# A change to a kernel

A Trainium2 kernel in raw Bass. Each change is traced through the code before it is run; then its result is given, and at the end why.

## The inputs

From the reference program:

~~~python
D_MODEL = 2048
BATCH = 1
SEQ = 256
DEPTH = 1
ATT_HEAD_DIM = 128
ATT_HEADS = D_MODEL // ATT_HEAD_DIM
ATT_KV_HEADS = ATT_HEADS // 4
ATT_GROUP = ATT_HEADS // ATT_KV_HEADS
WINDOW = 128
BLOCK = 128
ROPE_THETA = 10000.0
RWKV_HEAD_DIM = 64
RWKV_HEADS = D_MODEL // RWKV_HEAD_DIM
RWKV_DIM = RWKV_HEADS * RWKV_HEAD_DIM
DECAY_LORA = max(32, int(round(1.8 * D_MODEL ** 0.5 / 32)) * 32)
ICLR_LORA = max(32, int(round(1.8 * D_MODEL ** 0.5 / 32)) * 32)
GATE_LORA = max(32, int(round(0.6 * D_MODEL ** 0.8 / 32)) * 32)
D_FF = 4 * D_MODEL
NORM_EPS = 1e-6
GN_EPS = 64e-5
MASK_VALUE = -1e30
Q_COLS = ATT_HEADS * ATT_HEAD_DIM
KV_COLS = ATT_KV_HEADS * ATT_HEAD_DIM
SHIFT_SIZES = [RWKV_DIM, RWKV_DIM, RWKV_DIM, DECAY_LORA, DECAY_LORA, ICLR_LORA, ICLR_LORA, GATE_LORA]
SHIFT_COLS = sum(SHIFT_SIZES)
IN_SIZES = [Q_COLS, KV_COLS, KV_COLS, SHIFT_COLS, D_MODEL, D_MODEL]
IN_COLS = sum(IN_SIZES)
kernel_name = 'hybrid_swa_rwkv7_sandwich_block'
def setup_inputs(seed: int = 0) -> dict:
    key = jax.random.key(seed)
    ks = jax.random.split(key, 26)
    f32 = jnp.float32
    nrm = lambda k, shape, scale: scale * jax.random.normal(k, shape, f32)
    gain = lambda k: 1.0 + 0.05 * jax.random.normal(k, (DEPTH, D_MODEL), f32)
    return {
        'x': jax.random.normal(ks[0], (BATCH, SEQ, D_MODEL), f32),
        'norm_pre_mix': gain(ks[1]),
        'w_in': nrm(ks[2], (DEPTH, D_MODEL, IN_COLS), D_MODEL ** -0.5),
        'mu_shift': jax.random.uniform(ks[3], (DEPTH, SHIFT_COLS), f32),
        'attn_sink': nrm(ks[4], (DEPTH, ATT_HEADS), 0.5),
        'w0_fwd': jax.random.uniform(ks[5], (DEPTH, RWKV_DIM), f32, -4.0, 0.5),
        'w_up_fwd': nrm(ks[6], (DEPTH, DECAY_LORA, RWKV_DIM), 0.1),
        'w0_bwd': jax.random.uniform(ks[7], (DEPTH, RWKV_DIM), f32, -4.0, 0.5),
        'w_up_bwd': nrm(ks[8], (DEPTH, DECAY_LORA, RWKV_DIM), 0.1),
        'a0_fwd': nrm(ks[9], (DEPTH, RWKV_DIM), 0.1),
        'a_up_fwd': nrm(ks[10], (DEPTH, ICLR_LORA, RWKV_DIM), 0.1),
        'a0_bwd': nrm(ks[11], (DEPTH, RWKV_DIM), 0.1),
        'a_up_bwd': nrm(ks[12], (DEPTH, ICLR_LORA, RWKV_DIM), 0.1),
        'g_up': nrm(ks[13], (DEPTH, GATE_LORA, RWKV_DIM), GATE_LORA ** -0.5),
        'k_k': 0.85 + nrm(ks[14], (DEPTH, RWKV_DIM), 0.05),
        'k_a': 1.0 + nrm(ks[15], (DEPTH, RWKV_DIM), 0.05),
        'r_k': nrm(ks[16], (DEPTH, RWKV_DIM), 0.1),
        'ln_x_gain': gain(ks[17]),
        'ln_x_bias': nrm(ks[18], (DEPTH, RWKV_DIM), 0.01),
        'w_out': nrm(ks[19], (DEPTH, D_MODEL, D_MODEL), D_MODEL ** -0.5),
        'norm_post_mix': gain(ks[20]),
        'norm_pre_ffn': gain(ks[21]),
        'w_ffn_up': nrm(ks[22], (DEPTH, D_MODEL, D_FF), D_MODEL ** -0.5),
        'w_ffn_down': nrm(ks[23], (DEPTH, D_FF, D_MODEL), D_FF ** -0.5),
        'norm_post_ffn': gain(ks[24]),
    }
def setup_inputs(seed=0):
    import zlib
    import numpy as np
    out = dict(_drawn_inputs(seed))
    spreads = {}
    factors = {'attn_sink': 8.0, 'a0_fwd': 2.713, 'a0_bwd': 2.847, 'k_k': 3.049, 'ln_x_bias': 8.0}
    for name, (base, spread) in spreads.items():
        noise = np.random.default_rng([zlib.crc32(name.encode()), seed]).standard_normal(out[name].shape)
        drawn = base * np.exp(spread * noise) if base else spread * noise
        out[name] = __import__('jax').numpy.asarray(drawn.astype(out[name].dtype))
    for name, factor in factors.items():
        out[name] = (out[name] * factor).astype(out[name].dtype)
    return out
~~~

## The kernel

This version passes the check below. Parts that the changes do not touch are left out, as marked.

~~~python
from contextlib import ExitStack
import numpy as np
import concourse.bass as bass
from concourse import mybir
D = 2048
T = 256
P = 128
KT = D // P
HD = 128
KVH = 4
GRP = 4
PAIRS = D // P
# ... lines 13 to 26 left out
C_ID, C_GM, C_CENT, C_HALF, C_SEL = 0, 128, 640, 768, 896
# ... lines 28 to 33 left out
    def __init__(self, sem, per=1, base=0):
        self.sem, self.per, self.base = sem, per, base
    def n(self, count):
        return self.base + count
# ... lines 38 to 75 left out
def block_kernel(nc, I, cst_d, csa_d, lm_d, out_d):
# ... lines 77 to 80 left out
    with ctx:
# ... lines 82 to 94 left out
        small = sb("small", [P, 64])
        cells = sb("cells", [P, 8])
        epsh = sb("epsh", [P, 4])
        diag = sb("diag", [P, 2, P])
        ident = cst[:, C_ID:C_ID + P]
        centred, ones_half, hsel = cst[:, C_CENT:C_CENT + P], cst[:, C_HALF:C_HALF + P], cst[:, C_SEL:C_SEL + 2]
        PB = [ctx.enter_context(nc.psum_tensor(f"bank{b}", [P, 512], f32)) for b in range(8)]
# ... lines 102 to 111 left out
        xtok = sb("xtok", [P, 2, D], stack=att)
# ... lines 113 to 177 left out
        acc = sb("acc", [P, 2, D], stack=ffn)
        hres = sb("hres", [P, 2, D], stack=ffn)
# ... lines 180 to 190 left out
        for name, per in dict(
            ld_x=1, ld_c=1, ld_c2=1, ld_p=1, n_sq=8, n_st=2, n_pow=1, x_n=2, x_tp=1, x_hi=1, x_lo=1, prm_ms=1,
# ... lines 193 to 202 left out
            mg_hi=1, mg_lo=1, mg_last=1, x_free=1, part=1, p_ev=1, p_add=1, o_pl=1, o_cp=1, ld_h=1, ld_g=1, m_h=1,
            h_sc=1, h_tp=1, h_hi=1, h_lo=1, up_re=8, up_sq=8, up_hi=8, up_lo=8, dn_acc=4, f_g=1, f_last=1, f_o=1, ld_g2=1, done=1,
# ... lines 205 to 212 left out
        U_OUT = U_RW + 4 * PAIRS
        U_FF = U_OUT + 16
# ... lines 215 to 232 left out
        def kept(b, n):
            return acc[:, b, 512 * n:512 * n + 512]
        block = ctx.enter_context(nc.Block())
        @block.sync
        def _(sp):
            def load(u_static, u_count, src, n=P, style="B"):
# ... lines 239 to 245 left out
                sp.dma_start(dst, src).then_inc(raw_full[slot].sem, 16)
# ... lines 247 to 250 left out
            for b in range(2):
                sp.dma_start(xtok[:, b, :], I["x"][0][P * b:P * b + P, :]).then_inc(s["ld_x"].sem, 16)
# ... lines 253 to 314 left out
            with sp.Fori(0, FCH, 1) as i:
                for j in range(8):
                    load(U_FF + j, 16 * i + U_FF + j, w_up[:, bass.ds(P * j + 1024 * i, P)].rearrange("(k p) c -> p k c", p=P))
                for j in range(8):
                    nblk, kc = j // 2, j % 2
                    load(U_FF + 8 + j, 16 * i + U_FF + 8 + j,
                         w_dn[bass.ds(512 * kc + 1024 * i, 512), 512 * nblk:512 * nblk + 512].rearrange("(k p) c -> p k c", p=P), style="A")
            sp.wait_ge(s["m_h"].sem, s["m_h"].n(8))
            sp.dma_start(gain[:], I["norm_post_ffn"].partition_broadcast(P)[:, 0, :]).then_inc(s["ld_g2"].sem, 16)
            for b in range(2):
                for half in range(2):
                    sp.wait_ge(s["f_o"].sem, s["f_o"].n(2 * b + half + 1))
                    hs = slice(1024 * half, 1024 * half + 1024)
                    sp.dma_start(out_d[0][b * P:(b + 1) * P, hs], acc[:, b, hs]).then_inc(s["done"].sem, 16)
            sp.wait_ge(s["done"].sem, s["done"].n(64))
        @block.scalar
        def _(act):
# ... lines 332 to 347 left out
            for b in range(2):
                for q in range(4):
                    c = 4 * b + q
                    A.activation(squares_out[:, 512 * c:512 * c + 512], xtok[:, b, 512 * q:512 * q + 512], ACT.Square,
                                 accum_out=small[:, c:c + 1]).then_inc(s["n_sq"].sem, 1)
            def hi_parts(turned, hi, banks, col, k0=0, k1=KT):
                for k in range(k0, k1):
                    act.wait_ge(s[turned].sem, k // 2 + 1)
                    A.activation(xT[:, k, 0, :], banks[(k // 2) % 4][:, T * (k % 2):T * (k % 2) + T], ACT.Copy,
# ... lines 357 to 419 left out
            hi_parts("x_tp", "x_hi", PB[2:6], 80, 0, 8)
            cut_attention(1)
            hi_parts("x_tp", "x_hi", PB[2:6], 80, 8, KT)
# ... lines 423 to 596 left out
                             bias=pB[:, bass.ds(64 + i, 1)]).then_inc(s["y2"].sem, 1)
            for j in range(3):
                dense(j, 0)
                cut_pair(j, 0)
            squares(0)
            dense(3, 0)
            cut_pair(3, 0)
            key_parts(0)
            for j in range(6):
                low_rank(j)
                if j == 2:
                    decays(0)
                    decays_exp(0)
            dense(0, 1)
            act.wait_ge(s["vtp"].sem, s["vtp"].at(0))
            A.activation(Vt[:].rearrange("p a b -> p (a b)"), PB[2][:, T:2 * T], ACT.Copy).then_inc(s["vts"].sem, 1)
            cut_pair(0, 1)
            gate_up(0)
            dense(1, 1)
            cut_pair(1, 1)
            plain(0, 0)
            with act.Fori(0, PAIRS - 2, 1) as i:
                pair(i, i + 1, i + 1, i + 2)
            pair(PAIRS - 2, PAIRS - 1, PAIRS - 1, PAIRS)
            pair(PAIRS - 1, None, PAIRS, PAIRS + 1)
            cut_hi(U_OUT + 8, U_OUT + 8)
            act.wait_ge(s["y5"].sem, s["y5"].n(16))
            merged_hi(15, 16)
            act.dma_start(gain[:], I["norm_post_mix"].partition_broadcast(P)[:, 0, :]).then_inc(s["ld_g"].sem, 16)
            act.dma_start(hres[:], I["x"][0].rearrange("(b p) c -> p b c", p=P)).then_inc(s["ld_h"].sem, 16)
            cut_hi(U_OUT + 9, U_OUT + 9)
            for b in range(2):
                keep_part(1, b)
            for u in range(U_OUT + 10, U_OUT + 14):
                cut_hi(u, u)
            def squares_of(n):
                for b in range(2):
                    if n < 2:
                        act.wait_ge(s["p_add"].sem, s["p_add"].n(2 * n + b + 1))
                        src = kept(b, n)
                    else:
                        act.wait_ge(w_used.sem, w_used.n(U_OUT + 13 + n))
                        src = out_banks(n, 3)[b][:, :]
                    A.activation(junk[:, 2 * n + b, :], src, ACT.Square, accum_out=small[:, 16 + 4 * b + n:17 + 4 * b + n])\
                        .then_inc(s["n_sq"].sem, 1)
            for n in range(3):
                cut_hi(U_OUT + 14 + n, U_OUT + 14 + n)
                squares_of(n)
            squares_of(3)
            cut_hi(U_FF + 1, U_FF + 1)
            def sumsq(src, norm, b, q, scale=1.0):
                col = 16 * norm + 4 * b + q
# ... lines 649 to 656 stand in the diff
                slot = u_static % 4
                act.wait_ge(raw_full[slot].sem, raw_full[slot].n(raw_count(u_static) + (u - u_static) * 4))
                act.wait_ge(w_used.sem, w_used.n(u - 1))
                A.activation(whi[:, u_static % 2, 0:1024], raw[:, slot, 0:1024], ACT.Copy).then_inc(w_hi.sem, 1)
            def chunk(i, last):
                for j in range(16):
                    u = U_FF + j
                    if j < 8:
                        act.wait_ge(w_used.sem, w_used.n(16 * i + u + 1))
                        act.wait_ge(s["up_sq"].sem, s["up_sq"].at(i, j - 1) if j else s["up_sq"].before(i))
                        A.activation(fa[:, j % 2, :], PB[u % 2][:, 0:T], ACT.Relu).then_inc(s["up_re"].sem, 1)
                    if not (last and j >= 14):
                        cut_first(u + 2, 16 * i + u + 2)
                    if j < 8:
                        act.wait_ge(s["up_sq"].sem, s["up_sq"].at(i, j + 1))
                        A.activation(ft[:, j, 0, :], fs[:, j % 2, :], ACT.Copy).then_inc(s["up_hi"].sem, 1)
                    if not (last and j >= 14):
                        cut_hi(u + 2, 16 * i + u + 2, 1)
                    if last and j < 8:
                        act.wait_ge(s["m_h"].sem, s["m_h"].n(8))
                        act.wait_ge(s["n_sq"].sem, s["n_sq"].before(2))
                        sumsq(hres, 2, j // 4, j % 4)
                    if last and j in (11, 13, 15):
                        n = (j - 11) // 2
                        act.wait_ge(s["dn_acc"].sem, s["dn_acc"].at(i, n + 1))
                        for b in range(2):
                            sumsq_last(b, n)
            with act.Fori(0, FCH - 1, 1) as i:
                chunk(i, False)
            chunk(FCH - 1, True)
            for b in range(2):
                act.wait_ge(s["f_last"].sem, s["f_last"].n(b + 1))
                sumsq_last(b, 3)
        @block.vector
        def _(dve):
            V = nc.vector
            def cut_lo(u_static, u, half=None):
                dve.wait_ge(w_hi.sem, w_hi.n(2 * u + (1 if half == 0 else 2)))
                part = {None: slice(0, 2048), 0: slice(0, 1024), 1: slice(1024, 2048)}[half]
                x = V.tensor_tensor(wlo[:, u_static % 2, part], raw[:, u_static % 4, part], whi[:, u_static % 2, part].bitcast(f32),
                                    ALU.subtract)
                if half != 0:
                    x.then_inc(w_lo.sem, 1)
            def rstd(col, norm, eps=EPS):
                dve.wait_ge(s["n_sq"].sem, s["n_sq"].at(norm))
                V.tensor_reduce(small[:, col + 8:col + 10], small[:, col:col + 8].rearrange("p (b q) -> p b q", b=2), AX.X, ALU.add)\
                    .then_inc(s["n_st"].sem, 1)
                dve.wait_ge(s["n_st"].sem, s["n_st"].at(norm, 1))
                V.tensor_scalar(small[:, col + 10:col + 12], small[:, col + 8:col + 10], 1.0 / D, eps, ALU.mult, ALU.add)\
                    .then_inc(s["n_st"].sem, 1)
            V.memset(prow[:], 0.0).then_inc(s["prm_ms"].sem, 1)
            V.memset(epsh[:], -0.5).then_inc(s["exp_ms"].sem, 1)
# ... lines 709 to 714 left out
            def diagonals(norm, col, name):
                dve.wait_ge(s["n_pow"].sem, s["n_pow"].at(norm))
                for b in range(2):
                    V.tensor_scalar(diag[:, b, :], ident, small[:, col + 12 + b:col + 13 + b], None, ALU.mult).then_inc(s[name].sem, 1)
            def lo_parts(hi, lo, banks, col, k0=0, k1=KT):
                for k in range(k0, k1):
                    if k % 2 == 0:
                        dve.wait_ge(s[hi].sem, k + 2)
                    V.scalar_tensor_tensor(xT[:, k, 1, :], banks[(k // 2) % 4][:, T * (k % 2):T * (k % 2) + T], pB[:, col + k:col + k + 1],
                                           xT[:, k, 0, :].bitcast(f32), ALU.mult, ALU.subtract).then_inc(s[lo].sem, 1)
            diagonals(0, 0, "x_n")
            cut_lo(0, 0)
            lo_parts("x_hi", "x_lo", PB[2:6], 80, 0, 8)
            cut_lo(1, 1)
            lo_parts("x_hi", "x_lo", PB[2:6], 80, 8, KT)
# ... lines 730 to 839 left out
            class Prep:
# ... lines 841 to 868 left out
                def products(self, d):
                    w = self.w
                    w("decs", d + 1)
                    for tb in range(2):
                        src = dec[d][:, P * tb:P * tb + P]
                        if d == 0:
                            x = V.tensor_tensor_scan(Pd[0][:, tb, 1:P + 1], src, zero[:], P0SCALE, ALU.mult, ALU.add)
                        else:
                            x = V.tensor_tensor_scan(Pd[1][:, tb, 0:P][:, ::-1], src[:, ::-1], zero[:], P0SCALE, ALU.mult, ALU.add)
# ... lines 878 to 1097 left out
                cut_lo(u, u)
            def add_part(n):
                dve.wait_ge(w_used.sem, w_used.n(U_OUT + 13 + n))
                dve.wait_ge(s["p_ev"].sem, s["p_ev"].n(2 * n + 2))
                for b in range(2):
                    V.tensor_tensor(kept(b, n), kept(b, n), out_banks(n, 3)[b][:, :], ALU.add).then_inc(s["p_add"].sem, 1)
            def scaled(n):
                for b in range(2):
                    dve.wait_ge(s["n_sq"].sem, s["n_sq"].n(8 + 2 * n + b + 1))
                    x = V.tensor_tensor(kept(b, n), out_banks(n, 3)[b][:, :], gain[:, 512 * n:512 * n + 512], ALU.mult)
                x.then_inc(s["o_cp"].sem, 1)
            dve.wait_ge(s["ld_g"].sem, s["ld_g"].n(16))
            for n in range(2):
                add_part(n)
                cut_lo(U_OUT + 14 + n, U_OUT + 14 + n)
            cut_lo(U_FF, U_FF)
            scaled(2)
            scaled(3)
            rstd(16, 1, 4 * EPS)
            dve.wait_ge(s["n_pow"].sem, s["n_pow"].at(1))
            dve.wait_ge(s["ld_h"].sem, s["ld_h"].n(16))
            dve.wait_ge(s["o_cp"].sem, s["o_cp"].n(2))
            dve.wait_ge(s["o_pl"].sem, s["o_pl"].n(4))
            for q in range(4):
                for b in range(2):
                    hs = slice(512 * q, 512 * q + 512)
                    V.scalar_tensor_tensor(hres[:, b, hs], acc[:, b, hs], small[:, 28 + b:29 + b], hres[:, b, hs], ALU.mult, ALU.add)\
                        .then_inc(s["m_h"].sem, 1)
            lo_parts("h_hi", "h_lo", PB[4:8], 96, 0, 8)
            cut_lo(U_FF + 1, U_FF + 1)
            lo_parts("h_hi", "h_lo", PB[4:8], 96, 8, KT)
            def chunk(i, last, first=False):
                for j in range(16):
                    u = U_FF + j
                    if j < 8:
                        dve.wait_ge(s["up_re"].sem, s["up_re"].at(i, j + 1))
                        V.tensor_tensor(fs[:, j % 2, :], fa[:, j % 2, :], fa[:, j % 2, :], ALU.mult).then_inc(s["up_sq"].sem, 1)
                    if not (last and j >= 14):
                        dve.wait_ge(w_hi.sem, w_hi.n(2 * (16 * i + u) + 5))
                        V.tensor_tensor(wlo[:, u % 2, 0:1024], raw[:, (u + 2) % 4, 0:1024], whi[:, u % 2, 0:1024].bitcast(f32), ALU.subtract)
                    if j < 8:
                        dve.wait_ge(s["up_sq"].sem, s["up_sq"].at(i, j + 1))
                        dve.wait_ge(s["up_hi"].sem, s["up_hi"].at(i, j + 1))
                        V.tensor_tensor(ft[:, j, 1, :], fs[:, j % 2, :], ft[:, j, 0, :].bitcast(f32), ALU.subtract).then_inc(s["up_lo"].sem, 1)
                    if not (last and j >= 14):
                        dve.wait_ge(w_hi.sem, w_hi.n(2 * (16 * i + u) + 6))
                        V.tensor_tensor(wlo[:, u % 2, 1024:], raw[:, (u + 2) % 4, 1024:], whi[:, u % 2, 1024:].bitcast(f32), ALU.subtract)\
                            .then_inc(w_lo.sem, 1)
                    if j % 2 == 1 and j > 8:
                        n = (j - 9) // 2
                        if last and n == 0:
                            rstd(32, 2)
                            dve.wait_ge(s["n_st"].sem, s["n_st"].at(2))
                            V.reciprocal(small[:, 44:46], small[:, 42:44]).then_inc(s["h_sc"].sem, 1)
                        dve.wait_ge(w_used.sem, w_used.n(16 * i + u + 1))
                        for b in range(2):
                            bank = PB[2 + 2 * (n % 3) + b][:, :]
                            if first:
                                x = V.tensor_copy(kept(b, n), bank)
                            else:
                                x = V.tensor_tensor(kept(b, n), kept(b, n), bank, ALU.add)
                            if last and n == 3:
                                x.then_inc(s["f_last"].sem, 1)
                        if not (last and n == 3):
                            x.then_inc(s["dn_acc"].sem, 1)
            chunk(0, False, True)
            with dve.Fori(0, FCH - 2, 1) as i:
                chunk(i + 1, False)
            chunk(FCH - 1, True)
            dve.wait_ge(s["ld_g2"].sem, s["ld_g2"].n(16))
            for b in range(2):
                dve.wait_ge(s["f_last"].sem, s["f_last"].n(b + 1))
                x = V.tensor_tensor(fin[:, b, :], kept(b, 3), gain[:, 1536:], ALU.mult)
# ... lines 1171 to 1179 stand in the diff
            for b in range(2):
                finished(acc[:, b, 0:1024], acc[:, b, 0:1024], b, 0, 1024).then_inc(s["f_o"].sem, 1)
                finished(acc[:, b, 1024:1536], acc[:, b, 1024:1536], b, 1024, 1536)
                finished(acc[:, b, 1536:], fin[:, b, :], b, 1536, D).then_inc(s["f_o"].sem, 1)
        @block.gpsimd
        def _(pool):
            Gp = nc.gpsimd
            def power(norm, col):
                pool.wait_ge(s["n_st"].sem, s["n_st"].at(norm))
                Gp.tensor_tensor(small[:, col + 12:col + 14], small[:, col + 10:col + 12], epsh[:, 0:2], ALU.pow).then_inc(s["n_pow"].sem, 1)
            pool.wait_ge(s["exp_ms"].sem, s["exp_ms"].n(1))
            power(0, 0)
            pool.wait_ge(s["ld_c2"].sem, s["ld_c2"].n(32))
            Gp.memset(raw4[:], 0.0).then_inc(s["zr"].sem, 1)
            Gp.memset(lact[:], 0.0).then_inc(s["zr"].sem, 1)
            Gp.memset(zero[:], 0.0).then_inc(s["zr"].sem, 1)
            Gp.memset(Pd[0][:, :, 0:1], P0SCALE).then_inc(s["zr"].sem, 1)
            Gp.memset(Pd[1][:, :, P:P + 1], P0SCALE).then_inc(s["zr"].sem, 1)
            pool.wait_ge(s["prm_ev"].sem, s["prm_ev"].n(3))
            Gp.tensor_scalar(der[:, 0:64], pA[:, 48:112], 0.5, None, ALU.mult).then_inc(s["drv"].sem, 1)
            Gp.tensor_scalar(der[:, 64:80], pB[:, 16:32], 0.5, None, ALU.mult).then_inc(s["drv"].sem, 1)
            Gp.tensor_scalar(der[:, 80:96], pB[:, 16:32], -0.5, 1.0, ALU.mult, ALU.add).then_inc(s["drv"].sem, 1)
            Gp.tensor_scalar(der[:, 96:112], pB[:, 0:16], -1.0, None, ALU.mult).then_inc(s["drv"].sem, 1)
            pool.wait_ge(s["x_tp"].sem, s["x_tp"].n(8))
            for d in range(2):
                Gp.memset(G[:, :, d, :, :], 0.0).then_inc(s["zr"].sem, 1)
            pool.wait_ge(s["ld_c"].sem, s["ld_c"].n(16))
            pool.wait_ge(s["zr"].sem, s["zr"].n(7))
            for d in range(2):
                Gp.tensor_copy(G[:, 0, d, :, :], ident.unsqueeze(1).to_broadcast([P, 4, P])).then_inc(s["drv"].sem, 1)
            blocks = lambda t: t.rearrange("p (a b) -> p a b", a=2)
            def prep(n):
                w = lambda name, k=None: pool.wait_ge(s[name].sem, s[name].at(n, k))
                w("ssm")
                Gp.tensor_tensor(st[:, 4:8], st[:, 0:4], epsh[:, 0:4], ALU.pow).then_inc(s["rs"].sem, 1)
                incl = (Pd[0][:, :, 1:P + 1], Pd[1][:, :, 0:P])
                excl = (Pd[0][:, :, 0:P], Pd[1][:, :, 1:P + 1])
                pool.wait_ge(s["asc"].sem, s["asc"].before(n))
                for d in range(2):
                    w("scan", d + 1)
                    Gp.tensor_tensor(blocks(AR[d][:, 1, :]), blocks(sh[:, 0, :]), incl[d], ALU.mult)
                w("nkk")
                for d in range(2):
                    Gp.tensor_tensor(blocks(AR[d][:, 0, :]), blocks(kk[:]), excl[d], ALU.mult).then_inc(s["ar"].sem, 1)
                w("km2", 2)
                w("ss")
                Gp.tensor_tensor(nb[:, 1, :], km[0][:], km[1][:], ALU.add).then_inc(s["kbs"].sem, 1)
                w("kbs")
                w("rkd")
                Gp.tensor_tensor(rk[:], rk[:], nb[:, 1, :], ALU.mult).then_inc(s["t2"].sem, 1)
            def merged_lo(g, k0, k1):
                pool.wait_ge(s["mg_hi"].sem, s["mg_hi"].n(g + 1))
# ... lines 1232 to 1265 left out
                if isinstance(i, int) and i == PAIRS - 2:
                    merged_lo(2, 8, 12)
                w("vars")
                Gp.tensor_tensor(st[:, 4:8], st[:, 0:4], epsh[:, 0:4], ALU.pow).then_inc(s["vpow"].sem, 1)
            prep(0)
            with pool.Fori(0, PAIRS - 2, 1) as i:
                pair(i, i + 1)
            pair(PAIRS - 2, PAIRS - 1)
            pair(PAIRS - 1, None)
            pool.wait_ge(s["ld_g"].sem, s["ld_g"].n(16))
            for n in range(2):
                for b in range(2):
                    pool.wait_ge(s["n_sq"].sem, s["n_sq"].n(8 + 2 * n + b + 1))
                    Gp.tensor_tensor(kept(b, n), kept(b, n), gain[:, 512 * n:512 * n + 512], ALU.mult).then_inc(s["o_pl"].sem, 1)
            power(1, 16)
            pool.wait_ge(s["ld_g2"].sem, s["ld_g2"].n(16))
            for n in range(3):
                for b in range(2):
                    pool.wait_ge(s["n_sq"].sem, s["n_sq"].n(24 + 2 * n + b + 1))
                    Gp.tensor_tensor(kept(b, n), kept(b, n), gain[:, 512 * n:512 * n + 512], ALU.mult).then_inc(s["f_g"].sem, 1)
            power(3, 48)
        @block.tensor
        def _(pe):
            M = nc.tensor.matmul
            def unit_b(u_static, u, k0=0, k1=KT):
                if k0 == 0:
                    pe.wait_ge(w_lo.sem, w_lo.n(u + 1))
                bank = PB[u_static % 2]
                hi, lo = whi[:, u_static % 2, :], wlo[:, u_static % 2, :]
                for k in range(k0, k1):
                    h, l = hi[:, P * k:P * k + P], lo[:, P * k:P * k + P]
                    M(bank[:, 0:T], h, xT[:, k, 0, :], start=k == 0, stop=False)
                    M(bank[:, 0:T], h, xT[:, k, 1, :], start=False, stop=False)
                    x = M(bank[:, 0:T], l, xT[:, k, 0, :], start=False, stop=k == KT - 1)
                if k1 == KT:
                    x.then_inc(w_used.sem, 1)
            def unit_a(u_static, u, act_tiles, banks, first, last, done=None):
                pe.wait_ge(w_lo.sem, w_lo.n(u + 1))
                hi, lo = whi[:, u_static % 2, :], wlo[:, u_static % 2, :]
                for k in range(4):
                    t = act_tiles[k]
                    for b in range(2):
                        ah, al = t[:, 0, P * b:P * b + P], t[:, 1, P * b:P * b + P]
                        wh, wl = hi[:, 512 * k:512 * k + 512], lo[:, 512 * k:512 * k + 512]
                        f, e = first and k == 0, last and k == 3
                        M(banks[b][:, :], ah, wh, start=f, stop=False)
                        M(banks[b][:, :], ah, wl, start=False, stop=False)
                        x = M(banks[b][:, :], al, wh, start=False, stop=e)
                x.then_inc(w_used.sem, 1)
                return x
            pe.wait_ge(s["ld_c"].sem, s["ld_c"].n(16))
# ... lines 1317 to 1323 stand in the diff
                    if k2 >= 4:
                        pe.wait_ge(s[free].sem, 2 * (k2 - 3))
# ... lines 1326 to 1332 stand in the diff
                        products(k2 - 3)
                for k2 in range(5, 8):
                    products(k2)
            def scores(g, h):
                pe.wait_ge(s["k_r"].sem, s["k_r"].at(g))
                pe.wait_ge(s["q_r"].sem, s["q_r"].at(g, h + 1))
                pe.wait_ge(s["sc_m"].sem, s["sc_m"].at(g, h - 1) if h >= 2 else s["sc_m"].before(g))
                for qb in range(2):
                    x = M(PB[3 + h % 2][:, T * qb:T * qb + T], qr[:, h % 2, P * qb:P * qb + P], kr[:], start=True, stop=True)
                x.then_inc(s["sc"].sem, 1)
            def turn(g, h):
                pe.wait_ge(s["prn"].sem, s["prn"].at(g, h + 1))
                pe.wait_ge(s["p_T"].sem, s["p_T"].at(g, h) if h else s["p_T"].before(g))
                for sbk in range(2):
                    for qb in range(2):
                        x = nc.tensor.transpose(PB[5][:, T * sbk + P * qb:T * sbk + P * qb + P], prb[:, h % 2, qb, P * sbk:P * sbk + P], ident)
                x.then_inc(s["p_tp"].sem, 1)
            def weigh(g, h):
                pe.wait_ge(s["p_T"].sem, s["p_T"].at(g, h + 1))
                pe.wait_ge(s["v_tok"].sem, s["v_tok"].at(g))
                pe.wait_ge(s["o_ev"].sem, s["o_ev"].at(g, h) if h else s["o_ev"].before(g))
                for sbk in range(2):
                    x = M(PB[6][:, 0:T], vtok[:, sbk, :], prT[:, sbk, :], start=sbk == 0, stop=sbk == 1)
                x.then_inc(s["pv"].sem, 1)
            def step(j, g, hg, u_static, i=0):
                u = u_static + 6 * i
                if u_static >= 2:
                    pe.wait_ge(d_evac.sem, d_evac.n(u - 1))
                h = (j + 1) % 6
                if hg is not None and h < 4:
                    unit_b(u_static, u, 0, 4)
                    weigh(hg, h)
                    unit_b(u_static, u, 4, 8)
                else:
                    unit_b(u_static, u, 0, 8)
                if j == 2 and g is not None:
                    pe.wait_ge(d_evac.sem, d_evac.n(u))
                    for tb in range(2):
                        x = nc.tensor.transpose(PB[2][:, P * tb:P * tb + P], vf[:, P * tb:P * tb + P], ident)
                    x.then_inc(s["v_tp"].sem, 1)
                h = (j + 3) % 6
                if hg is not None and h < 4:
                    scores(hg, h)
                unit_b(u_static, u, 8, KT)
# ... lines 1377 to 1383 stand in the diff
                for j in (3, 4, 5):
                    step(j, i, i, j, i)
                for j in (0, 1, 2):
                    step(j, i + 1, i, 6 + j, i)
            for j in (3, 4, 5):
                step(j, KVH - 1, KVH - 1, 18 + j)
            for j in (0, 1, 2):
                step(j, None, KVH - 1, U_GA + j)
            pe.wait_ge(d_evac.sem, d_evac.n(U_GA + 2))
            unit_b(U_GA + 3, U_GA + 3)
            with pe.Fori(0, 3, 1) as i:
                for j in range(4):
                    pe.wait_ge(d_evac.sem, d_evac.n(4 * i + 4 + U_GA + j - 1))
                    unit_b(U_GA + j, 4 * i + 4 + U_GA + j)
            def low_rank(j):
                pe.wait_ge(d_evac.sem, d_evac.n(U_LO + j - 1))
                unit_b(U_LO + j, U_LO + j)
            def out_part(j, k0=0, k1=KT):
                u, (n, kc), banks = U_OUT + j, OUT[j], out_banks(*OUT[j])
                hi, lo = whi[:, u % 2, :], wlo[:, u % 2, :]
                if k0 == 0:
                    pe.wait_ge(w_lo.sem, w_lo.n(u + 1))
                    if kc < 3:
                        pe.wait_ge(s["mg_lo"].sem, s["mg_lo"].n(kc + 1))
                    else:
                        pe.wait_ge(s["mg_lo"].sem, s["mg_lo"].n(4))
                        pe.wait_ge(s["mg_last"].sem, s["mg_last"].n(1))
                for c in range((k0 + 1) // 2, (k1 + 1) // 2):
                    b, k = c // 4, c % 4
                    if k == 0 and j == 0:
                        pe.wait_ge(d_evac.sem, d_evac.n(U_OUT - 1 + b))
                    elif k == 0 and j in (3, 12):
                        pe.wait_ge(s["p_ev"].sem, s["p_ev"].n((1 if j == 3 else 3) + b))
                    t, dst = xT[:, 4 * kc + k, :, P * b:P * b + P], banks[b][:, :]
                    wh, wl = hi[:, 512 * k:512 * k + 512], lo[:, 512 * k:512 * k + 512]
                    fresh = k == 0 and (kc == 0 or n < 2 and kc == 3)
                    ends = k == 3 and (kc == 3 or n < 2 and kc == 2)
                    M(dst, t[:, 0, :], wh, start=fresh, stop=False)
                    M(dst, t[:, 0, :], wl, start=False, stop=False)
                    x = M(dst, t[:, 1, :], wh, start=False, stop=ends)
                    if c == 3 and n < 2 and kc == 2:
                        x.then_inc(s["part"].sem, 1)
                if k1 == KT:
                    x.then_inc(w_used.sem, 1)
            def dense(j, n, k0=0, k1=KT):
                if isinstance(n, int) and n >= PAIRS:
                    out_part(4 * (n - PAIRS) + j, k0, k1)
                    return
                u_static, u = pair_unit(j, n)
                if k0 == 0:
                    pe.wait_ge(d_evac.sem, d_evac.n(u - 1))
# ... lines 1435 to 1437 left out
                for k in range(k0, k1):
                    M(bank[:, :], hi[:, P * k:P * k + P], xT[:, k, :, :], start=k == 0, stop=False)
                    x = M(bank[:, 0:T], lo[:, P * k:P * k + P], xT[:, k, 0, :], start=False, stop=k == KT - 1)
# ... lines 1441 to 1445 left out
            class Prep:
# ... lines 1447 to 1449 left out
                def lora_w(self):
                    n = self.n
                    pe.wait_ge(s["up_ld"].sem, s["up_ld"].n(16 * 5 * n + 80))
                    for q in range(2):
                        x = M(PB[2][:, T * q:T * q + T], upw[0:DL, q, :], lact[0:DL, q, :], start=True, stop=True)
                    inc(x, "lw")
                def lora_a(self):
                    for q in range(2):
                        x = M(PB[3][:, T * q:T * q + T], upw[0:DL, 2 + q, :], lact[0:DL, 2 + q, :], start=True, stop=True)
                    inc(x, "la")
                def squares(self):
                    self.w("sqd")
                    for tb in range(2):
                        x = M(PB[7][:, 2 * tb:2 * tb + 2], sq[:, P * tb:P * tb + P], hsel, start=True, stop=True)
                    inc(x, "ss")
                def norms(self):
                    self.w("rrep")
                    for tb in range(2):
                        x = M(PB[7][:, P * tb:P * tb + P], rep[:, tb, :], ident, start=True, stop=True)
                    inc(x, "rbc")
            class Gram:
# ... lines 1471 to 1473 left out
                def values(self):
                    self.w("shifted")
                    self.w("tws")
                    for tb in range(2):
                        x = M(PB[2][:, T + P * tb:T + P * tb + P], sh[:, 2, P * tb:P * tb + P], centred, start=True, stop=True)
                    inc(x, "vtp")
                def gate(self):
                    self.w("vts")
                    for q in range(2):
                        x = M(PB[2][:, 0:T], upg[:, q, :], gact[:, q, :], start=q == 0, stop=q == 1)
                    inc(x, "lg")
                def heads(self, g):
# ... lines 1486 to 1500 left out
                    for a, src in enumerate((bh[d], kh[d])):
                        for h in range(2):
                            hp = slice(64 * h, 64 * h + 64)
                            x = M(PB[3 + 2 * d + h][:, T * a:T * a + T], src[hp, ts], AR[d][hp, :, ts], start=True, stop=True)
                    inc(x, "gram")
                def bonus(self):
# ... lines 1507 to 1509 left out
                    x = M(PB[7][:, T:2 * T], ones_half, rk[:], start=True, stop=True)
                    inc(x, "bonm")
            def pair(i, n, d1, d2):
# ... lines 1513 to 1522 left out
                def plain(d):
                    w("dt0", d + 1)
                    w("gmask", 6)
                    for q in range(4):
                        x = nc.tensor.transpose(PB[4 - d][:, P * q:P * q + P], inverse_of(q // 2, 2 * d + q % 2).bitcast(f32), ident)
                    inc(x, "d0p")
                def blocks_w(l, d):
# ... lines 1530 to 1536 left out
                    for h in range(2):
                        x = M(in_blocks(PB[4 - d][:, P * h:P * h + P], l), CT[d][:, h, :], woven(Dm, l, 2 * d + h, 1), start=True, stop=True)
                    inc(x, "wmm")
                def blocks_d(l, d):
# ... lines 1541 to 1552 left out
                    for h in range(2):
                        x = M(in_blocks(bt[:, P * h:P * h + P], l), W[d][:, h, :], woven(DT, l, 2 * d + h, 1), start=True, stop=True)
                    inc(x, "dtm")
                    if l < LV - 1:
                        w("tse", nn)
                        for h in range(2):
                            x = M(bd[:, P * h:P * h + P], TS[d][:, h, :], W[d][:, h, :], start=True, stop=True)
# ... lines 1560 to 1574 left out
                for d in range(2):
                    ts = slice(P * d, P * d + P)
                    for a, src in enumerate((kh[d], bh[d])):
                        x = nc.tensor.transpose(PB[3][:, P * (2 * d + a):P * (2 * d + a) + P], src[:, ts], ident)
# ... lines 1579 to 1583 left out
                for c in range(2):
# ... lines 1585 to 1589 left out
                    for d in range(2):
                        tb = c if d == 0 else 1 - c
                        if c == 1:
                            M(PB[4][:, P * d:P * d + P], AS[:, d, 0, :], Sm[:, d, :], start=first, stop=False, skip_group_check=True)
                            first = False
                        for h in range(2):
                            q, o = 2 * tb + h, slice(64 * (2 * d + h), 64 * (2 * d + h) + 64)
                            x = M(PB[4][:, o], gram_of(d, q, 2), Vt[:, tb, 64 * h:64 * h + 64], start=first, stop=False, skip_group_check=True)
# ... lines 1598 to 1604 left out
                    for d in range(2):
                        tb = c if d == 0 else 1 - c
                        for h in range(2):
                            q, e = 2 * tb + h, 2 * d + h
                            x = M(PB[5][:, 64 * e:64 * e + 64], inverse_of(d, q), rhs[:, e, :], start=True, stop=True)
# ... lines 1610 to 1612 left out
                    for d in range(2):
                        tb = c if d == 0 else 1 - c
                        for h in range(2):
                            q, e = 2 * tb + h, 2 * d + h
                            x = M(PB[4][:, 64 * e:64 * e + 64], gram_of(d, q, 0), U[:, c, e, :], start=False, stop=True, skip_group_check=True)
# ... lines 1618 to 1624 left out
                    for d in range(2):
                        tb = c if d == 0 else 1 - c
                        for h in range(2):
                            q, e = 2 * tb + h, 2 * d + h
                            x = M(PB[5][:, T + 64 * e:T + 64 * e + 64], inverse_of(d, q), rhs[:, e, :], start=True, stop=True)
                    inc(x, "dum")
                    dense(c, d2, *cuts[3])
                    if c == 0:
# ... lines 1633 to 1636 left out
                        for d in range(2):
                            o = PB[6][:, P * d:P * d + P]
                            M(o, KB[:, 2 * d, :], Vt[:, d, :], start=True, stop=False)
                            x = M(o, KB[:, 2 * d + 1, :], U[:, 0, 2 * d:2 * d + 2, :].rearrange("p a b -> p (a b)"), start=False, stop=True)
# ... lines 1641 to 1647 left out
                for tb in range(2):
                    ts = slice(P * tb, P * tb + P)
                    d2nd = 1 if tb == 0 else 0
                    M(PB[2][:, ts], Sm[:, d2nd, :], AS[:, d2nd, 1, :], start=True, stop=False, skip_group_check=True)
                    for d in range(2):
                        c = tb if d == 0 else 1 - tb
                        for h in range(2):
                            hp, q = slice(64 * h, 64 * h + 64), 2 * tb + h
                            M(PB[2][hp, ts], Vt[:, tb, hp], gram_of(d, q, 3), start=False, stop=False, skip_group_check=True)
                        for h in range(2):
                            hp, q = slice(64 * h, 64 * h + 64), 2 * tb + h
                            x = M(PB[2][hp, ts], U[:, c, 2 * d + h, :], gram_of(d, q, 1), start=False, stop=d == 1, skip_group_check=True)
# ... lines 1660 to 1665 left out
                w("ysqs")
                for tb in range(2):
                    x = M(PB[7][:, 2 * tb:2 * tb + 2], ysq[:, P * tb:P * tb + P], hsel, start=True, stop=True)
                inc(x, "var")
                if gram:
                    gram.heads(2)
                    gram.gate()
                    gram.heads(3)
                    gram.bonus()
                    dense(2, d2, 0, EARLY)
                else:
                    out_part(6, 4, 12)
                w("vrep")
                for tb in range(2):
                    x = M(PB[7][:, P * tb:P * tb + P], rep[:, tb, :], ident, start=True, stop=True)
                inc(x, "vbc")
            for j in range(4):
                dense(j, 0)
            p0 = Prep(0)
            p0.squares()
            low_rank(0)
            p0.norms()
            low_rank(1)
            low_rank(2)
            pe.wait_ge(s["lo_act"].sem, s["lo_act"].n(2))
            p0.lora_w()
            low_rank(3)
            low_rank(4)
            pe.wait_ge(s["lo_sh"].sem, s["lo_sh"].n(4))
            p0.lora_a()
            low_rank(5)
            dense(0, 1)
            g0 = Gram(0)
            g0.values()
            g0.heads(0)
            g0.heads(1)
            dense(1, 1)
            pe.wait_ge(s["lo_fin"].sem, s["lo_fin"].n(1))
            g0.gate()
            g0.heads(2)
            g0.heads(3)
            g0.bonus()
            dense(2, 1, 0, EARLY)
            with pe.Fori(0, PAIRS - 2, 1) as i:
                pair(i, i + 1, i + 1, i + 2)
            pair(PAIRS - 2, PAIRS - 1, PAIRS - 1, PAIRS)
            pair(PAIRS - 1, None, PAIRS, PAIRS + 1)
            out_part(6, 12, KT)
            for j in range(7, 16):
                out_part(j)
            pe.wait_ge(s["p_add"].sem, s["p_add"].n(4))
# ... lines 1717 to 1723 stand in the diff
                    unit_b(U_FF + j, 16 * i + U_FF + j)
                for j in range(8):
                    n, kc = j // 2, j % 2
                    pe.wait_ge(s["up_lo"].sem, s["up_lo"].at(i, 4 * kc + 4))
                    if kc == 0:
                        pe.wait_ge(s["dn_acc"].sem, s["dn_acc"].at(i, n - 2) if n >= 3 else s["dn_acc"].before(i))
                    x = unit_a(U_FF + 8 + j, 16 * i + U_FF + 8 + j, [ft[:, 4 * kc + k, :, :] for k in range(4)],
                               PB[2 + 2 * (n % 3):4 + 2 * (n % 3)], kc == 0, kc == 1)
            ffn_chunk(0, 1)
            with pe.Fori(0, FCH - 1, 1) as i:
                ffn_chunk(i + 1, 0)
INS = ["x", "norm_pre_mix", "w_in", "mu_shift", "attn_sink", "w0_fwd", "w_up_fwd", "w0_bwd", "w_up_bwd", "a0_fwd", "a_up_fwd",
       "a0_bwd", "a_up_bwd", "g_up", "k_k", "k_a", "r_k", "ln_x_gain", "ln_x_bias", "w_out", "norm_post_mix", "norm_pre_ffn",
       "w_ffn_up", "w_ffn_down", "norm_post_ffn"]
def kernel(**inputs):
    import numpy as _np
    import concourse.bacc as _bacc
    from concourse import mybir as _mybir
    from concourse.bass_utils import run_bass_kernel_spmd as _run
    nc = _bacc.Bacc("TRN2", target_bir_lowering=False, num_devices=1)
    arrays, aps = {}, {}
    c, a, lm = constants()
    for name, arr in [(n, _np.ascontiguousarray(inputs[n])) for n in INS] + [("constants", c), ("attn_constants", a), ("level_masks", lm)]:
        arrays[f"in_{name}"] = arr
        aps[name] = nc.dram_tensor(f"in_{name}", arr.shape, _mybir.dt.from_np(arr.dtype), kind="ExternalInput").ap()
    out = nc.dram_tensor("out", (1, T, D), _mybir.dt.float32, kind="ExternalOutput").ap()
    block_kernel(nc, aps, aps["constants"], aps["attn_constants"], aps["level_masks"], out)
    r = _run(nc, [arrays], core_ids=[0])
    return r.results[0]["out"]
~~~

## The check

Each version is built for the chip and then run in the instruction-level simulator with its race detector on. The run must end, and the outputs must be finite and agree with the reference within bounds. A version can fail by a data race, a semaphore race, a deadlock, NaN or inf, wrong values, a read of memory that it has not written, or a refusal by the build. The simulator fills memory that was never written with NaN and refuses most reads of bytes that still belong to an earlier tile.

## Change 1, to the kernel above

~~~diff
--- before.py
+++ after.py
@@ -649,8 +649,8 @@
                 A.activation(junk[:, 4 * b + q, :], src[:, b, 512 * q:512 * q + 512], ACT.Square, scale=scale,
                              accum_out=small[:, col:col + 1]).then_inc(s["n_sq"].sem, 1)
             def sumsq_last(b, n):
-                act.wait_ge(s["h_sc"].sem, s["h_sc"].n(1))
-                sumsq(acc, 3, b, n, small[:, 44 + b:45 + b])
+                act.wait_ge(s["h_sc"].sem, s["h_sc"].n(2))
+                sumsq(acc, 3, b, n, small[:, 46 + b:47 + b])
             act.wait_ge(w_used.sem, w_used.n(U_FF))
             hi_parts("h_tp", "h_hi", PB[4:8], 96)
             def cut_first(u_static, u):
@@ -1171,9 +1171,9 @@
             x.then_inc(s["f_g"].sem, 1)
             rstd(48, 3)
             dve.wait_ge(s["n_pow"].sem, s["n_pow"].at(2))
-            dve.wait_ge(s["h_sc"].sem, s["h_sc"].n(1))
-            V.tensor_tensor(small[:, 60:62], small[:, 60:62], small[:, 44:46], ALU.mult).then_inc(s["h_sc"].sem, 1)
             dve.wait_ge(s["h_sc"].sem, s["h_sc"].n(2))
+            V.tensor_tensor(small[:, 60:62], small[:, 60:62], small[:, 46:48], ALU.mult).then_inc(s["h_sc"].sem, 1)
+            dve.wait_ge(s["h_sc"].sem, s["h_sc"].n(3))
             dve.wait_ge(s["f_g"].sem, s["f_g"].n(7))
             def finished(dst, src, b, c0, c1):
                 return V.scalar_tensor_tensor(dst, src, small[:, 60 + b:61 + b], hres[:, b, c0:c1], ALU.mult, ALU.add)
@@ -1317,7 +1317,7 @@
             pe.wait_ge(s["ld_p"].sem, s["ld_p"].n(16 * (len(PARAMS_A) + len(PARAMS_B) + 3)))
             for q in range(3):
                 nc.tensor.transpose(PB[7][:, P * q:P * q + P], prow[:, q, :], ident).then_inc(s["prm_tp"].sem, 1)
-            def token_tiles(src, turn_with, banks, ready, free, done, u_static, u):
+            def token_tiles(src, banks, ready, free, done, u_static, u):
                 products = lambda k2: (pe.wait_ge(s[free].sem, 2 * k2 + 2), unit_b(u_static, u, 2 * k2, 2 * k2 + 2))
                 for k2 in range(KT // 2):
                     ready(k2)
@@ -1326,7 +1326,7 @@
                     for kk_ in range(2):
                         for b in range(2):
                             k = 2 * k2 + kk_
-                            x = M(banks[k2 % 4][:, T * kk_ + P * b:T * kk_ + P * b + P], src[:, b, P * k:P * k + P], turn_with[b],
+                            x = M(banks[k2 % 4][:, T * kk_ + P * b:T * kk_ + P * b + P], src[:, b, P * k:P * k + P], diag[:, b, :],
                                   start=True, stop=True)
                     x.then_inc(s[done].sem, 1)
                     if k2 >= 3:
@@ -1377,7 +1377,7 @@
                 h = (j + 2) % 6
                 if hg is not None and h < 4:
                     turn(hg, h)
-            token_tiles(xtok, [diag[:, 0, :], diag[:, 1, :]], PB[2:6], lambda k2: pe.wait_ge(s["x_n"].sem, 2), "x_lo", "x_tp", 0, 0)
+            token_tiles(xtok, PB[2:6], lambda k2: pe.wait_ge(s["x_n"].sem, 2), "x_lo", "x_tp", 0, 0)
             for j in (1, 2):
                 step(j, 0, None, j)
             with pe.Fori(0, KVH - 1, 1) as i:
@@ -1717,7 +1717,7 @@
             for _ in range(IDLE):
                 M(PB[2][:, 0:P], ident, ident, start=True, stop=True)
             pe.wait_ge(s["o_cp"].sem, s["o_cp"].n(2))
-            token_tiles(hres, [ident, ident], PB[4:8], lambda k2: pe.wait_ge(s["m_h"].sem, s["m_h"].n(2 * (k2 // 2) + 2)), "h_lo", "h_tp", U_FF, U_FF)
+            token_tiles(hres, PB[4:8], lambda k2: pe.wait_ge(s["m_h"].sem, s["m_h"].n(2 * (k2 // 2) + 2)), "h_lo", "h_tp", U_FF, U_FF)
             def ffn_chunk(i, first_unit):
                 for j in range(first_unit, 8):
                     pe.wait_ge(s["up_re"].sem, s["up_re"].at(i, j - 1) if j >= 2 else s["up_re"].before(i))
~~~

### Trace

1. The hunks in order.
   - Hunk 1 (scalar, `sumsq_last`): the wait on `h_sc` rises from `n(1)` to `n(2)`, and the scale operand moves from `small[:, 44+b]` to `small[:, 46+b]`.
   - Hunk 2 (vector tail): the wait before the product rises from `n(1)` to `n(2)`, the factor moves from `small[:, 44:46]` to `small[:, 46:48]`, and the wait after it rises from `n(2)` to `n(3)`.
   - Hunk 3 (tensor, `token_tiles`): the parameter `turn_with` goes away.
   - Hunk 4: the moving operand of the turning matmul becomes `diag[:, b, :]`.
   - Hunk 5: the first call drops its list of the two `diag` halves.
   - Hunk 6: the second call drops `[ident, ident]`, so turning `hres` into `PB[4:8]` now uses `diag`.
   - Every hunk keeps its line numbers (649, 1171, 1317, 1326, 1377, 1717 on both sides), so no line was inserted or removed anywhere between them.

2. Hunks 3 to 5, names and shapes. `token_tiles` now takes `src, banks, ready, free, done, u_static, u`. The call with `xtok` passes seven arguments in that order, and so does the call with `hres`. The stationary operand is `src[:, b, P*k:P*k+P]` and the moving one is `diag[:, b, :]`, [128, 128] from `sb("diag", [P, 2, P])`. For the first call this is the same operand as before, since the old list held `diag[:, 0, :]` and `diag[:, 1, :]`. The first call is unchanged in effect.

3. Hunk 6: who writes `diag` before the `hres` turn? The printed writer is `diagonals(0, 0, "x_n")`, which multiplies `ident` by `small[:, 12+b]`, the rstd of x. PE waited for `x_n` at 2 before its first read, so those bytes are ordered and finite for the second read too. No `diagonals(2, ...)` is printed between `m_h` and the second `lo_parts`. So `hres` is turned with x's per-token rstd, where before it was turned with the identity.

4. What that scaling means. The path is relu then square, so a token factor r on the turned rows comes out as r squared after the FFN. Formerly the missing norm was made good by `V.reciprocal(small[:, 44:46], small[:, 42:44])`, which is 1/(mean square of h + eps). With r the rstd of x, the right factor becomes that reciprocal times the mean square of x plus eps, which stands in `small[:, 10:12]`. The new name `small[:, 46:48]` would hold such a product. The idea is sound if somebody forms it.

5. Who writes `small[:, 46:48]`? Candidates:
   - `rstd(32, 2)` writes columns 40:42 and 42:44.
   - The reciprocal writes 44:46.
   - `sumsq` for norm 2 writes 32..39, and for norm 3 it writes 48..55.
   - `power(3, 48)` writes 60:62. `power(1, 16)` writes 28:30. `power(0, 0)` writes 12:14.
   
   No printed line writes 46 or 47. The place where one would belong, after the reciprocal at `if last and n == 0`, is printed and holds only the reciprocal. The diff adds nothing there.

6. Now the counter. Which instructions increment `h_sc`? It is declared `h_sc=1`. The printed increments are the reciprocal, once, in `chunk(FCH - 1, True)` at j = 9, n = 0, and the tail product `V.tensor_tensor(small[:, 60:62], ...)`. Before the change the thresholds matched exactly: 1 after the reciprocal, 2 after the product. The change asks for 2 before the product and 3 after it, with the same two increments. Could a left-out line add one? Left-out lines are those untouched by the change. An extra increment there would have let the old `n(1)` be met without the reciprocal, or the old `n(2)` without the product, contrary to the evident pairing.

7. Scalar, last chunk, by hand. At j = 8, 9 and 10 the ACT cuts units U_FF+10, +11 and +12. At j = 11, `cut_first` and `cut_hi` serve unit U_FF+13, then `last and j in (11, 13, 15)` gives n = 0. The wait `s["dn_acc"].at(i, 1)` is met by DVE's accumulation at j = 9. Then `sumsq_last(0, 0)` waits for `h_sc` at 2. DVE has executed `rstd(32, 2)` and the reciprocal, so `h_sc` is 1. ACT stops there, its queue in order.

8. Vector, last chunk. Can DVE reach the second increment? At j = 11 it accumulates n = 1 once PE has used unit U_FF+11. At j = 12 it waits `w_hi.n(2 * (16 * i + u) + 5)`, the first half of unit U_FF+14. That cut is issued by ACT at its j = 12, behind the stalled `sumsq_last(0, 0)`. DVE stops at j = 12. PE stops at unit U_FF+14 for want of `w_lo`.

9. Would the cycle go away if DVE got past j = 12? The tail first runs `rstd(48, 3)`, which waits for `n_sq` at norm 3. Those increments are the norm-3 `sumsq` calls, all behind the same `h_sc` wait on ACT. Past that, `dve.wait_ge(s["h_sc"].sem, s["h_sc"].n(2))` stands directly before the product that would be the second increment, and it waits for itself. Three links each hold the same value at 1.

10. The other engines. GpSimd stands at `n_sq.n(24 + ...)` for the norm-3 counts, its multiplications by `gain` unreached. SP stands at `f_o.n(1)`. Nothing else moves `h_sc`.

11. Earlier faults? The second turn keeps its waits: `m_h` for `hres`, `o_cp` for the banks, `h_lo` for reuse of `PB[4:8]`. `diag` has no printed writer after `x_n`, so no race is visible. Values in `xT` are finite, as both factors are. The norm-2 sums in the last chunk read `hres` itself and are untouched by the scaling. So the run proceeds to the last FFN chunk without a printed fault.

12. Weighing. The unwritten columns 46:48 would be a read of unwritten memory, but every reader stands behind `h_sc.n(2)`, which is never met, so that fault stays masked. The stall holds on every schedule, because only one of the required two increments can precede the waits. The forecast is a hang in the last FFN chunk, with ACT at `sumsq_last(0, 0)`, DVE at j = 12 and PE at unit U_FF+14. The remaining doubt lies only in left-out lines.

Verdict before the run: it deadlocks (chance of passing: 3 in 100).

### Result

The version deadlocked.

~~~text
DeadlockException: Deadlock detected!
simulate(): machine quiescent with 59 timeline(s) still parked — deadlock:
  core 0 I-1872: parked on SemWait { wait: SyncWait { sync_type: semaphore, id: 240, ant_name: Some("h_sc"), wait_mode: sem_ge_imm, wait_value: Some(2), wait_reg: None }, receive_overhead_ns: 8 }
  core 0 I-3725: parked on SemWait { wait: SyncWait { sync_type: semaphore, id: 104, ant_name: Some("w_hi"), wait_mode: sem_ge_imm, wait_value: Some(505), wait_reg: None }, receive_overhead_ns: 7 }
[cut]
~~~

## Trying a fix

Steps 6 to 8 found it: I-1872 is ACT at `h_sc` 2, and I-3725 is DVE at `w_hi` 505, j = 12. The list is cut. A repair must supply step 5's missing product `small[:, 44:46]` times `small[:, 10:12]` in 46:48, incrementing `h_sc` after the reciprocal.

~~~diff
--- before.py
+++ after.py
@@ -1150,4 +1150,6 @@
                             dve.wait_ge(s["n_st"].sem, s["n_st"].at(2))
                             V.reciprocal(small[:, 44:46], small[:, 42:44]).then_inc(s["h_sc"].sem, 1)
+                            dve.wait_ge(s["h_sc"].sem, s["h_sc"].n(1))
+                            V.tensor_tensor(small[:, 46:48], small[:, 44:46], small[:, 10:12], ALU.mult).then_inc(s["h_sc"].sem, 1)
                         dve.wait_ge(w_used.sem, w_used.n(16 * i + u + 1))
                         for b in range(2):
~~~

The reciprocal brings `h_sc` to 1, the new product to 2 and the tail product to 3, as the changed waits ask. The factor, mean square of x plus eps over that of h plus eps, cancels the squared token scale from `diag`. The wait at 1 orders the new read of 44:46. The remaining risk is a left-out line that rewrites `small[:, 10:12]`, columns 46:48 or `diag`; none is printed, so a pass is likely. Chance of passing: 90 in 100.

The patched version passed the check.

The run confirms that the added product gives `h_sc` its missing count and columns 46:48 their value; the patched version was not run on a chip. This cures the fault and gives up no part of the change. The new wait for 1 is needed, since the product reads what the reciprocal writes. The run does not test the count and the scale factor apart.

## Why change 1 failed

The deciding rule comes from the code: no wait can be met above the increments that can run before it. Before the change each `h_sc` threshold equalled the increments ahead of it, and the readers took the columns that the reciprocal had written. The Trainium skill's page on debugging hangs names unsatisfiable semaphore waits as a cause, so a chip would hang too (not run).

The trace in hindsight. The forecast was right, by the real cause. Step 6 decided it, and steps 7 and 8 placed the stall.

Step 6 closed partly on left-out lines, by the pairing of counts in the passing kernel; the parked wait for 2 settles that no unseen instruction raised `h_sc` in time. The masked second fault of steps 5 and 12, the unwritten 46:48, is absent from the patched version: its added line writes them before the count reaches 2.

To carry over. When a change raises the thresholds on a semaphore and moves readers to new columns, count the increments that can run before each wait and find the instruction that writes those columns.
